# A change to a kernel

A Trainium2 kernel in Tile. Each change is traced through the code before it is run; then its result is given, and at the end why.

## The inputs

From the reference program:

~~~python
D_MODEL = 1024
BATCH = 1
SEQ = 128
DEPTH = 1
DEC_BATCH = 1
DEC_SEQ = 1024
PAST_LEN = 128
GRID_W = 64
D_INNER = 2 * D_MODEL
D_SSD = D_INNER // 2
D_CM = D_INNER - D_SSD
SSD_HEAD_DIM = 64
N_SSD_HEADS = D_SSD // SSD_HEAD_DIM
N_SSD_GROUPS = 4
D_STATE = 128
D_CONV = 5
SSD_CHUNK = 128
CM_CHUNK = 128
N_CM_HEADS = 8
CM_HEAD_DIM = D_CM // N_CM_HEADS
D_FF = 4 * D_MODEL
N_MOD = 6
EPS = 1e-6
D_XBC = D_SSD + 2 * N_SSD_GROUPS * D_STATE
D_IN_PROJ = D_SSD + D_XBC + 2 * N_SSD_HEADS + 2 * D_CM
SPLITS = (D_SSD, D_SSD + D_XBC, D_SSD + D_XBC + 2 * N_SSD_HEADS, D_SSD + D_XBC + 2 * N_SSD_HEADS + D_CM)
kernel_name = "hybrid_ssd_chunkmlp_diffusion_step"
_first_inputs = setup_inputs
_narrow_inputs = setup_inputs
~~~

The reference program's inputs, by name, type and shape:

~~~text
x_prompt: float32 [1, 128, 1024]
x_sample: float32 [1, 1024, 1024]
state_ssd: float32 [1, 1, 2, 16, 64, 128]
c: float32 [1, 1024]
c_ctx: float32 [1024]
w_ada: float32 [1, 1024, 6144]
b_ada: float32 [1, 6144]
norm1_g: float32 [1, 1024]
w_in: float32 [1, 1024, 5152]
conv_w: float32 [1, 5, 2048]
conv_b: float32 [1, 2048]
dt_bias: float32 [1, 2, 16]
A_log: float32 [1, 2, 16]
d_skip: float32 [1, 16]
ssd_norm_g: float32 [1, 1024]
cm_ln_g: float32 [1, 1024]
cm_ln_b: float32 [1, 1024]
cm_w_s: float32 [1, 8, 128, 128]
cm_b_s: float32 [1, 8, 128]
w_out: float32 [1, 2048, 1024]
norm2_g: float32 [1, 1024]
w_ff1: float32 [1, 1024, 4096]
w_ff2: float32 [1, 4096, 1024]
final_norm_g: float32 [1024]
~~~

## The kernel

This version passes the check below. Parts that the changes do not touch are left out, as marked.

~~~python
from contextlib import ExitStack
import concourse.bass as bass
import concourse.tile as tile
from concourse import mybir
from concourse.masks import make_identity
from concourse._compat import with_exitstack
F32 = mybir.dt.float32
F32R = mybir.dt.float32r
AF = mybir.ActivationFunctionType
ALU = mybir.AluOpType
AX = mybir.AxisListType
P = 128
D = 1024
KD = 8
TP = 128
TS = 1024
T = TP + TS
NT = T // P
SL = 384
NS = T // SL
NH = 16
EPS = 1e-6
DFF = 4096
NV = 352
FB = 2
NEG = -1.0e9
_COLS = [("b_ada", 48), ("norm1_g", 8), ("norm2_g", 8), ("ssd_norm_g", 8), ("final_norm_g", 8), ("conv_b", 16),
         ("cm_ln_g", 8), ("cm_ln_b", 8), ("c", 8), ("c_ctx", 8), ("d_skip", 8), ("conv_w", 80)]
NCOL = sum(n for _, n in _COLS)
N_PM = 4
LAG_CONV = 4
Y_WEIGH = 3
Y_ST1 = 1
Y_ST2 = 2
Y_FWD = 1
Y_CHUNK = 2
Y_ADA = 3
AT_ADA = 27
AT_ROW = 8
FIRST = 7
LAG_MIX = 8
LAG_DECAY = 8
AT_N = (9, 14)
M_W2 = 4
AT_C = (1, 4)
AHEAD = 1
LO_DVE = "z"
MATS_AT = (0, 4, 8)
U_AT = (0, 2, 5, 7, 8)
TB = 288
NQ = T // (2 * TB)
NB = DFF // P // 4 - 1
SLOT = ((0, 3), (1, 2))
BANK = {6: 0, 1: 1, 2: 1, 5: 2, 3: 2, 7: 3, 4: 3}
W_OF = {1: 6, 2: 0, 4: 1, 5: 2, 6: 3, 7: 4, 3: 5}
H_OF = {1: 0, 2: 1, 3: 2, 5: 3, 6: 4, 7: 5, 4: 6}
RAW = ((0,1), (1,0), (0, 1))
W0 = (((0, 2),), ((2, 3), (3, 4)), ((4, 6),), ((6, 8),))
KG = ((0, 3), (3, 6), (6, 8))
def cut(c0, c1):
    if c0 < TP < c1:
        return [(c0, TP, 0), (TP, c1, 1)]
    return [(c0, c1, int(c0 >= TP))]
def parts(s):
    return cut(s * SL, (s + 1) * SL)
def scols(s):
    return slice(s * SL, (s + 1) * SL)
def cc(c):
    return slice(c * P + 4, c * P + 4 + P) if c else slice(0, P)
@with_exitstack
def hybrid_layer(ctx, tc, i, y_out, st_out):
    nc = tc.nc
    PS = bass.MemoryType.PSUM
    PE = mybir.EngineType.PE
    cst = ctx.enter_context(tc.tile_pool(name="cst", bufs=1))
    dr = ctx.enter_context(tc.tile_pool(name="dr", bufs=1, space=bass.MemoryType.DRAM))
    held = ExitStack()
    wp = held.enter_context(tc.tile_pool(name="wp", bufs=2, reuse_waits="tile"))
    hp = held.enter_context(tc.tile_pool(name="hp", bufs=6, reuse_waits="tile"))
    pm = held.enter_context(tc.tile_pool(name="pm", bufs=N_PM, space=PS, reuse_waits="tile"))
    pq = held.enter_context(tc.tile_pool(name="pq", bufs=1, space=PS, reuse_waits="tile"))
    stack = ExitStack()
    pools = {}
    def phase(side="left", **sizes):
        nonlocal stack
        stack.close()
        stack = ExitStack()
        for nm in list(pools):
            if nm not in ("x1", "sq", "hid1"):
                del pools[nm]
        for nm, n in sizes.items():
            pools[nm] = stack.enter_context(tc.tile_pool(name=nm, bufs=n, side=side, reuse_waits="tile"))
    def tl(tag, name, shape, dtype=F32):
        return pools[tag].tile([P] + list(shape), dtype, tag=tag, name=name)
    def big(name, shape, dtype=F32):
        return tl("b", name, shape, dtype)
    def med(name, shape=(SL,)):
        return tl("m", name, shape)
    def hpair(name):
        return tuple(hp.tile([P, KD, SL], F32R, tag="h", name=f"{name}{x}") for x in "hl")
    def mps(name="acc", w=SL):
        return pm.tile([P, 512], F32, tag="acc", name=name)[:, :w]
    def bank(tag, name, shape):
        return pq.tile([P] + list(shape), F32, tag=tag, name=name, bufs={"tp": 2, "S": 1, "y": 5 - N_PM}[tag])
    xT_d = dr.tile([NS, P, KD, SL], F32, name="xT_d")
    mix_d = dr.tile([P, KD, T], F32, name="mix_d")
    xc_d = [dr.tile([P, T], F32, name=f"xc_d{k}") for k in range(KD)]
    y_d = [dr.tile([P, 2, T], F32, name=f"y_d{g}") for g in range(4)]
    yz_d = [dr.tile([P, T], F32, name=f"yz_d{k}") for k in range(KD)]
    ycm_d = [dr.tile([P, T], F32, name=f"ycm_d{k}") for k in range(KD)]
    sq_d = dr.tile([P, T], F32, name="sq_d")
    arow_d = dr.tile([NT, 32, P], F32, name="arow_d")
    x1_d = dr.tile([P, KD, T], F32, name="x1_d")
    hid_d = [dr.tile([NQ, 7, P, 2, 2, TB], F32, name=f"hid_d{n}") for n in range(NB)]
    end_d = [[dr.tile([P, 2, 2, TB], F32, name=f"end_d{t}{n}") for n in range(2)] for t in range(2 * NQ)]
    vec = cst.tile([P, NCOL], F32, name="vec")
    nc.sync.dma_start(vec, i["vec"])
    eps_t = cst.tile([P, 1], F32, name="eps_t")
    nc.vector.memset(eps_t, EPS)
    ones = cst.tile([P, P], F32, name="ones")
    nc.vector.memset(ones, 1.0)
    ident = cst.tile([P, P], F32, name="ident")
# ... lines 123 to 128 left out
    def vcols(nm):
        return vec[:, off[nm][0]:off[nm][0] + off[nm][1]]
    def vcol(nm, k):
        return vec[:, off[nm][0] + k:off[nm][0] + k + 1]
    modT = cst.tile([P, 48, 2], F32, name="modT")
    gain1 = cst.tile([P, KD, 2], F32, name="gain1")
    gain2 = cst.tile([P, KD, 2], F32, name="gain2")
    g_half = cst.tile([P, KD], F32, name="g_half")
    dtr, lcol, wst, atot = (cst.tile([P, NT, 32], F32, name=nm) for nm in ("dtr", "lcol", "wst", "atot"))
    def split(hi, lo, src, lo_eng):
        nc.scalar.copy(hi, src)
        lo_eng.tensor_tensor(out=lo, in0=src, in1=hi.bitcast(F32), op=ALU.subtract)
    def wtile(src, name, tag="w", lo_eng=None):
        if tag == "w":
            raw = wp.tile([P, KD, P], F32, tag="raw", name=name + "r", bufs=2)
            hi, lo = (wp.tile([P, KD, P], F32R, tag="w", name=name + x, bufs=4) for x in "hl")
        else:
            raw = tl(tag + "r", name + "r", (KD, P))
            hi, lo = (tl(tag, name + x, (KD, P), F32R) for x in "hl")
        nc.sync.dma_start(raw, src)
        split(hi, lo, raw, lo_eng or nc.gpsimd)
        return hi, lo
    def product(ps, w, act, beside=None):
        wh, wl = w
        ah, al = act
        n = 0
        for k in range(KD):
            for a, b in ((wh, ah), (wh, al), (wl, ah)):
                nc.tensor.matmul(ps, a[:, k, :], b[:, k, :], start=n == 0, stop=n == 3 * KD - 1)
                n += 1
                if beside and n % KD == 0:
                    beside()
    def rms_factor(reds, name):
        w = reds[0].shape[-1]
        ps = mps(name + "p", w)
        for n, r in enumerate(reds):
            nc.tensor.matmul(ps, ones, r, start=n == 0, stop=n == len(reds) - 1)
        rs = med(name + "s", (w,))
        nc.scalar.activation(rs, ps, AF.Sqrt, bias=eps_t, scale=1.0 / D)
        nc.vector.reciprocal(rs, rs)
        return rs
    def modulate(xk, s, gain, sh0, hs, rs, ks=range(KD)):
        c0 = s * SL
        for a, b, v in parts(s):
            r = slice(a - c0, b - c0)
            for k in ks:
                o = med("hn")[:, :b - a]
                nc.vector.scalar_tensor_tensor(out=o, in0=xk[k][:, r], scalar=gain[:, k, v:v + 1], in1=rs[:, r],
                                               op0=ALU.mult, op1=ALU.mult)
                nc.scalar.activation(hs[0][:, k, r], o, AF.Identity, bias=modT[:, sh0 + k, v:v + 1])
                nc.vector.scalar_tensor_tensor(out=hs[1][:, k, r], in0=o, scalar=modT[:, sh0 + k, v:v + 1],
                                               in1=hs[0][:, k, r].bitcast(F32), op0=ALU.add, op1=ALU.subtract)
    phase("right", b=14, vg=4, m=4, xm=2, wa=2, ws=2, tab=1, cond=1, am=1)
    tab = tl("tab", "tab", (320,))
    nc.sync.dma_start(tab, i["sincos"])
    cw = cst.tile([P, 80], F32, name="cw")
    nc.vector.tensor_scalar(out=cw, in0=vcols("conv_w"), scalar1=0.5, scalar2=None, op0=ALU.mult)
    cbh = cst.tile([P, 16], F32, name="cbh")
    nc.vector.tensor_scalar(out=cbh, in0=vcols("conv_b"), scalar1=0.5, scalar2=None, op0=ALU.mult)
    nc.vector.tensor_scalar(out=g_half, in0=vcols("ssd_norm_g"), scalar1=0.5, scalar2=None, op0=ALU.mult)
    cv = tl("cond", "cond", (KD, 32))
    nc.vector.memset(cv, 0.0)
    for v, nm in ((0, "c_ctx"), (1, "c")):
        th = cst.tile([P, KD], F32, name=f"th{v}")
        nc.scalar.activation(th, vcols(nm), AF.Tanh, scale=0.5)
        nc.vector.scalar_tensor_tensor(out=th, in0=th, scalar=1.0, in1=vcols(nm), op0=ALU.add, op1=ALU.mult)
        nc.vector.tensor_scalar(out=cv[:, :, v], in0=th, scalar1=0.5, scalar2=None, op0=ALU.mult)
    loaded = {}
    def first_ada(q):
# ... lines 198 to 222 left out
    def ada(r):
        ps = bank("S", "adaps", (512,))
        for k in range(KD):
            for j2 in range(2):
                wa = tl("wa", "wa", (D,)) if j2 else wp.tile([P, D], F32, tag="raw", name="wa", bufs=2)
# ... lines 228 to 234 left out
        am = wp.tile([P, 512], F32, tag="raw", name="am", bufs=2)
# ... lines 236 to 246 left out
    def mkgain(g, sc0, nm):
        for v in range(2):
            nc.vector.scalar_tensor_tensor(out=g[:, :, v], in0=modT[:, sc0:sc0 + 8, v], scalar=1.0,
                                           in1=vcols(nm), op0=ALU.add, op1=ALU.mult)
    def place(x, k, s, eng):
        for a, b, v in parts(s):
            if v == 0:
                continue
            o = x[:, a - s * SL:b - s * SL].rearrange("p (r c) -> p r c", c=64)
            r0, r1 = (a - TP) // 64, (b - TP) // 64
            if k < 4:
                pos = tab[:, k * 16 + r0:k * 16 + r1].unsqueeze(2).to_broadcast([P, r1 - r0, 64])
            else:
                pos = tab[:, 64 * (k - 3):64 * (k - 2)].unsqueeze(1).to_broadcast([P, r1 - r0, 64])
            eng.tensor_tensor(out=o, in0=o, in1=pos, op=ALU.add)
    def square(x, acc):
        sq = med("sq")
        nc.scalar.activation(sq, x, AF.Square)
        if acc is not None:
            nc.vector.tensor_tensor(out=sq, in0=sq, in1=acc, op=ALU.add)
        return sq
    def first_norm(s):
        acc = None
        if s < 2:
            x = hp.tile([P, KD, SL], F32, tag="h", name=f"x{s}")
# ... lines 272 to 290 left out
    xk, acc = first_norm(0)
    rs = rms_factor([acc], "n")
    wv = []
    def wv_tiles(n):
        for a, b in KG:
            if n == 0 and a < 6:
                wv.append([wp.tile([P, 3, NV], F32R, tag="w", name="wv" + x, bufs=4) for x in "hl"])
            else:
                wv.append([big("wv" + x, (3, NV), F32R) for x in "hl"])
    def load_wv(n, pieces, eng=nc.gpsimd):
        for a, b in pieces:
            wh, wl = wv[3 * n + a // 3]
            r = slice(a % 3, a % 3 + b - a)
            raw = tl("wa", "vraw", (3, NV)) if RAW[n][a % len(RAW[n])] else wp.tile([P, 3, NV], F32, tag="raw", name="vraw", bufs=2)
            raw = raw[:, :b - a, :]
            d = nc.sync.dma_start(raw, i["w_v"][n, :, a:b, :])
            split(wh[:, r, :], wl[:, r, :], raw, eng)
        return d.ins
# ... lines 309 to 313 left out
    def spawn(gen, delay, kind=0):
        work.append([clock[0] + delay, gen, kind])
    def tick():
        clock[0] += 1
        for kind in (0, 1, 2):
            for w in sorted((w for w in work if w[2] == kind), key=lambda w: w[0]):
                if w[0] > clock[0]:
                    break
                d = next(w[1], 0)
                if d == 0:
                    work.remove(w)
                    break
                w[0] = clock[0] + abs(d)
                if d > 0:
                    break
    def wait_for(key):
        while key not in done:
            yield -1
    def v_products(n, k, js, pss, s):
        for j, ps in zip(js, pss):
            tt = slice(j * P, (j + 1) * P)
            a, b = h[s][0][:, k, tt], h[s][1][:, k, tt]
            wh, wl = (x[:, k % 3, :] for x in wv[3 * n + k // 3])
            for e, (x, w) in enumerate(((a, wh), (a, wl), (b, wh))):
                nc.tensor.matmul(ps[:, :NV], x, w, start=k == e == 0, stop=k == KD - 1 and e == 2)
            clock[1] += 3
            if clock[1] >= KD:
                clock[1] -= KD
                tick()
    early_ps = [[mps("vps") for _ in range(3)], [bank("S", "vps", (NV,)), bank("tp", "vps", (NV,)), mps("vps")]]
    row = cst.tile([P, 64 + NH], F32, name="row")
    todo = [(n, k) for q in range(0, KD, 2) for n in range(2) for k in (q, q + 1)]
    t = 0
    for q in range(4):
        for _ in first_ada(q):
            if todo and t >= FIRST:
                n, k = todo.pop(0)
                v_products(n, k, range(3), early_ps[n], 0)
# ... lines 352 to 357 left out
        if q == 0:
            nc.sync.dma_start(row, i["rows"][0].partition_broadcast(P))
        modulate(xk, 0, gain1, 0, h[0], rs, (2 * q, 2 * q + 1))
    with tc.issue_after(latest):
        h.append(hpair("h1"))
        x1 = first_norm(1)
        wv_tiles(2)
# ... lines 365 to 367 left out
    with tc.issue_after(latest):
        nc.sync.dma_start(bsb, i["cm_b_s"][0].partition_broadcast(P))
        nc.sync.dma_start(wsT, i["w_s"])
    def row_sums():
        for q in range(2):
            ps = bank("tp", "rps", (4, P))
            nc.tensor.matmul(ps, ones, wsT[:, 4 * q:4 * q + 4, :], start=True, stop=True)
            for j in range(4):
                k = 4 * q + j
                nc.vector.scalar_tensor_tensor(out=bsb[:, k, :], in0=ps[:, j, :], scalar=vcol("cm_ln_b", k),
                                               in1=bsb[:, k, :], op0=ALU.mult, op1=ALU.add)
            yield 3
    def x_stores():
        for s, x in ((0, xk), (1, x1[0])):
            for k in range(KD):
                nc.sync.dma_start(xT_d[s, :, k, :], x[k])
    def next_norm(s, xk, acc):
        rs = rms_factor([acc], "n")
        modulate(xk, s, gain1, 0, h[s], rs)
        yield 1
    def later_ada():
        yield from ada(1)
        yield from ada(2)
        mkgain(gain2, 32, "norm2_g")
    def mix(s, vgs):
        mv = wp.tile([P, 3, 2], F32, tag="mv", name="mv")
        for j in range(3):
            st6 = wp.tile([P, 2, 6], F32, tag="st6", name="st6")
# ... lines 396 to 398 left out
        rstd = wp.tile([P, 3], F32, tag="rstd", name="rstd")
        nc.scalar.activation(rstd, mv[:, :, 1], AF.Sqrt, bias=eps_t)
        nc.vector.reciprocal(rstd, rstd)
        for j in range(3):
            nc.vector.tensor_scalar(out=vgs[j], in0=vgs[j], scalar1=mv[:, j, 0:1], scalar2=rstd[:, j:j + 1],
                                    op0=ALU.subtract, op1=ALU.mult)
        yield LAG_MIX
        for j in range(3):
            t, vg = 3 * s + j, vgs[j]
            mx = vg.rearrange("p (k q) -> p k q", q=P)
            for q in range(2):
                ps = bank("y" if q else "tp", "cps", (4, P))
                for e in range(4):
                    k = 4 * q + e
                    nc.tensor.matmul(ps[:, e, :], vg[:, k * P:(k + 1) * P], wsT[:, k, :], start=True, stop=True)
                for e in range(4):
                    k = 4 * q + e
# ... lines 416 to 419 left out
    def decay_rates():
        A, t0, t1, t2 = (x.rearrange("p c h -> p (c h)") for x in (dtr, wst, atot, lcol))
        nc.vector.tensor_scalar(out=t0, in0=A, scalar1=-1.0, scalar2=None, op0=ALU.mult)
        nc.vector.tensor_tensor(out=t0, in0=t0, in1=A, op=ALU.min)
        nc.scalar.activation(t1, t0, AF.Exp)
        nc.vector.tensor_scalar(out=t0, in0=t1, scalar1=2.0, scalar2=None, op0=ALU.add)
        nc.vector.reciprocal(t0, t0)
# ... lines 427 to 436 left out
        nc.vector.tensor_tensor(out=t2, in0=t2, in1=A, op=ALU.min)
        nc.scalar.activation(row[:, 32:64], row[:, 32:64], AF.Exp)
        nc.vector.scalar_tensor_tensor(out=atot, in0=wst, scalar=-1.0,
                                       in1=row[:, 32:64].unsqueeze(1).to_broadcast([P, NT, 32]), op0=ALU.mult, op1=ALU.mult)
        tri = med("tri", (2, P))
        for d, sg in ((0, 1), (1, -1)):
            nc.gpsimd.affine_select(out=tri[:, d, :], in_=ones, pattern=[[sg, P]], base=0, channel_multiplier=-sg,
                                    compare_op=ALU.is_ge, fill=0.0)
        yield LAG_DECAY
        def dirs(t, d):
            return t.rearrange("p c (g d e) -> p (c g) d e", d=2, e=4)[:, :, d, :]
        for d in range(2):
            ps = bank("tp", "aps", (4 * NT, 4))
            nc.tensor.matmul(ps, tri[:, d, :], dirs(atot, d), start=True, stop=True)
            nc.vector.tensor_copy(dirs(dtr, d), ps)
            yield 1
        ps = bank("y", "tps", (NT, 32))
        nc.tensor.matmul(ps, ones, atot, start=True, stop=True)
        dec = med("dec")[:, :NT * 32].rearrange("p (c h) -> p c h", h=32)
        nc.vector.tensor_tensor(out=dec, in0=ps, in1=dtr, op=ALU.subtract)
        nc.scalar.activation(dec, dec, AF.Exp)
        nc.vector.tensor_tensor(out=wst, in0=dec, in1=wst, op=ALU.mult)
        nc.scalar.activation(atot, ps, AF.Exp)
        nc.vector.tensor_tensor(out=lcol, in0=lcol, in1=dtr, op=ALU.subtract)
        yield 2
        for c0 in range(0, NT, 3):
            ps = bank("tp", "arp", (3, P))
            for c in range(3):
                nc.tensor.transpose(ps[:32, c, :], dtr[:, c0 + c, :], ident)
            arw = med("arw", (3, P))
            nc.vector.tensor_copy(arw[:32], ps[:32])
            nc.sync.dma_start(arow_d[c0:c0 + 3].rearrange("c h t -> h c t"), arw[:32])
            yield 2
    stream = []
# ... lines 471 to 476 left out
    for s in range(NS):
        vgs = [tl("vg", "vg", (D,)) for _ in range(3)]
        if s + 1 < NS:
            if s:
                h.append(hpair(f"h{s + 1}"))
            with tc.issue_after(latest):
                spawn(next_norm(s + 1, *(first_norm(s + 1) if s else x1)), AT_N[s])
        if s == 0:
            with tc.issue_after(latest):
                x_stores()
        for n in range(3):
            early = s == 0 and n < 2
            for js in ((0, 1, 2),) if early else ((0,), (1,), (2,)):
                pss = early_ps[n] if early else [mps("vps")]
                for k in [k for m, k in todo if m == n] if early else range(KD):
                    v_products(n, k, js, pss, s)
                for j, ps in zip(js, pss):
                    t = 3 * s + j
                    if n == 0:
                        nc.vector.tensor_tensor(out=dtr[:, t, :], in0=ps[:, 0:32], in1=row[:, 0:32], op=ALU.add)
                        nc.scalar.activation(vgs[j][:, 0:NV - 32], ps[:, 32:NV], AF.Gelu_apprx_tanh)
                    else:
                        nc.scalar.activation(vgs[j][:, n * NV - 32:(n + 1) * NV - 32], ps[:, 0:NV], AF.Gelu_apprx_tanh)
            if s == NS - 1 and n == 0:
                spawn(decay_rates(), 0)
        spawn(mix(s, vgs), 0)
    wn = wtile(i["w_in"][stream[0][2]], "wi")
    first = []
    for s in range(NS):
        first.append(mps("ips"))
        product(first[s], wn, h[s], tick)
    while work:
        tick()
    phase("right", xtm=1, mask=1, st=6, M=3, xw=1, xs=6, hf=2, yo=2, cb=1, H=2, B=2, cv=4, xp=2, m=2)
    mask = tl("mask", "mask", (2, P))
    nc.gpsimd.memset(mask, 0.0)
    for d, sg in ((0, 1), (1, -1)):
        nc.gpsimd.affine_select(out=mask[:, d, :], in_=mask[:, d, :], pattern=[[sg, P]], base=0, channel_multiplier=-sg,
                                compare_op=ALU.is_ge, fill=NEG)
    class Group:
        xtm = None
        n_x = 0
    def conv(kind, g, m, xp):
        acc = tl("cv", "cv", (1156,))
        nc.scalar.activation(acc, xp[:, 0:1156], AF.Identity, bias=cbh[:, m:m + 1], scale=cw[:, m:m + 1])
        yield 1
        for k in range(1, 5):
            nc.vector.scalar_tensor_tensor(out=acc, in0=xp[:, k:k + 1156], scalar=cw[:, 16 * k + m:16 * k + m + 1],
                                           in1=acc, op0=ALU.mult, op1=ALU.add)
            yield 1
        nc.scalar.activation(xp[:, 0:1156], acc, AF.Tanh)
        nc.vector.scalar_tensor_tensor(out=acc, in0=xp[:, 0:1156], scalar=1.0, in1=acc, op0=ALU.add, op1=ALU.mult)
        G = groups[g]
        if kind == "B":
            G.BT = acc
            spawn(b_tail(G, g), LAG_CONV)
        elif kind == "C":
            G.CT = acc
            spawn(c_tail(G, g), LAG_CONV)
        else:
            nc.sync.dma_start(xc_d[m][:, 0:TP], acc[:, 0:TP])
# ... lines 538 to 541 left out
    def totm(src, put, gap):
        for c0 in range(0, NT, 4):
            n = min(4, NT - c0)
            ps = bank("tp", "tmp", (4, P))
            for c in range(n):
                nc.tensor.transpose(ps[:, c, :], src[:, cc(c0 + c)], ident)
            put(c0, c0 + n, ps[:, :n, :])
            yield gap
    def b_tail(G, g):
        if g:
            yield from wait_for(("states", g - 1))
        G.Bh, G.Bl = (tl("B", "B" + x, (NT, P), F32R) for x in "hl")
        def put(a, b, ps):
            nc.scalar.copy(G.Bh[:, a:b, :], ps)
            nc.vector.tensor_tensor(out=G.Bl[:, a:b, :], in0=ps, in1=G.Bh[:, a:b, :].bitcast(F32), op=ALU.subtract)
        yield from totm(G.BT, put, 1)
    def c_tail(G, g):
        if g:
            yield from wait_for(("scan", g - 1))
        G.cb = tl("cb", "cb", (NT, P))
        for c0 in range(0, NT, 4):
            n = min(4, NT - c0)
            ps = bank("tp", "cbp", (4, P))
            for c in range(n):
                nc.tensor.matmul(ps[:, c, :], G.BT[:, cc(c0 + c)], G.CT[:, cc(c0 + c)], start=True, stop=True)
            nc.scalar.copy(G.cb[:, c0:c0 + n, :], ps[:, :n, :])
            yield 1
    def x_tail(G, g, e, src):
        if g:
            yield from wait_for(("scan", g - 1))
        if G.xtm is None:
            G.xtm = tl("xtm", "xtm", (NT, 256))
        def put(a, b, ps):
            nc.scalar.copy(G.xtm[:, a:b, e * P:(e + 1) * P], ps)
        yield from totm(src, put, 1)
        G.n_x += 1
        if G.n_x == 2:
            done.add(("x", g))
    def heads(t):
        return t.rearrange("p (h q) -> p h q", q=64)
    def scan(g, G):
        def wcol(t, c, d):
            a = 8 * g + 4 * d
            return t[:, c, a:a + 4].unsqueeze(2).to_broadcast([P, 4, 64])
        yield from wait_for(("x", g))
        Ht = [tl("H", "H", (4, 256)) for _ in range(2)]
        Hb = [Ht[c // 4][:, c % 4, :] for c in range(8)]
        Hf = tl("hf", "Hf", (256,))
        nc.sync.dma_start(Hf, i["state"][g, :, 0, :])
        nc.sync.dma_start(Hb[7], i["state"][g, :, 1, :])
        def weigh(c, d):
            xw = tl("xw", "xw", (256,))
            nc.vector.tensor_tensor(out=heads(xw), in0=heads(G.xtm[:, c, :]), in1=wcol(wst, c, d), op=ALU.mult)
            xh, xl = (tl("xs", "xw" + x, (256,), F32R) for x in "hl")
            split(xh, xl, xw, nc.vector)
            return xh, xl
        def state(c, w, ps):
            xh, xl = w
            for n, (a, b) in enumerate(((G.Bh, xh), (G.Bh, xl), (G.Bl, xh))):
                nc.tensor.matmul(ps, a[:, c, :], b, start=n == 0, stop=n == 2)
        def decay(d, c, a, b):
            nc.gpsimd.tensor_tensor(out=heads(b), in0=heads(a), in1=wcol(atot, c, d), op=ALU.mult)
        def mats(c):
            ap = tl("st", "ap", (8, P))
            nc.sync.dma_start(ap, arow_d[c, 8 * g:8 * g + 8, :].partition_broadcast(P))
            ea = None
            if c:
                ea = tl("st", "ea", (8, P))
                nc.scalar.activation(ea, ap, AF.Exp)
                nc.gpsimd.tensor_tensor(out=ea, in0=ea, in1=G.CT[:, cc(c)].unsqueeze(1).to_broadcast([P, 8, P]), op=ALU.mult)
            nc.vector.tensor_tensor(out=ap.rearrange("p (d e) i -> p d e i", d=2), in0=ap.rearrange("p (d e) i -> p d e i", d=2),
                                    in1=mask.unsqueeze(2).to_broadcast([P, 2, 4, P]), op=ALU.add)
            for e in range(8):
                nc.scalar.activation(ap[:, e, :], ap[:, e, :], AF.Exp, bias=lcol[:, c, 8 * g + e:8 * g + e + 1])
            M = tl("M", "M", (4, P))
            nc.vector.tensor_tensor(out=M, in0=ap[:, 0:4], in1=ap[:, 4:8], op=ALU.add)
            nc.gpsimd.tensor_tensor(out=M, in0=M, in1=G.cb[:, c, :].unsqueeze(1).to_broadcast([P, 4, P]), op=ALU.mult)
            return M, ea
        todo = [(0, 0), (0, 1)] + [(c, 1) for c in range(8, 1, -1)]
        todo += [(c, 0) for c in range(1, 8)]
        ws = [weigh(*todo[n]) for n in range(AHEAD)]
        def weighed(n):
            if n + AHEAD < len(todo):
                ws.append(weigh(*todo[n + AHEAD]))
            return ws[n]
        decay(1, 8, Hb[7], Hb[6])
        yield Y_WEIGH
        ps = None
        nxt = []
        for n, (c, d) in enumerate(todo[:9]):
            if n % 2 == 0:
                ps = bank("S", "Sps", (2, 256))
            state(c, weighed(n), ps[:, n % 2, :])
            if n == 1:
                so = tl("st", "so", (2, 256))
                nc.vector.tensor_copy(so, ps)
                nc.sync.dma_start(st_out[g], so)
            elif n > 1:
                nc.vector.tensor_tensor(out=Hb[c - 2], in0=Hb[c - 2], in1=ps[:, n % 2, :], op=ALU.add)
                if c > 2:
                    decay(1, c - 1, Hb[c - 2], Hb[c - 3])
            if n in MATS_AT:
                nxt.append(mats(len(nxt)))
            yield Y_ST1 if n % 2 == 0 else Y_ST2
        yield 2
        Hn = tl("hf", "Hf", (256,))
        decay(0, 1, Hf, Hn)
        for c in range(NT):
            M, ea = nxt.pop(0)
            if 0 < c < 8:
                ps = bank("S", "Sps", (2, 256))
                state(c, weighed(8 + c), ps[:, 0, :])
                nc.vector.tensor_tensor(out=Hn, in0=Hn, in1=ps[:, 0, :], op=ALU.add)
                if c == 7:
                    done.add(("states", g))
                yield Y_FWD
            if c + len(MATS_AT) < NT:
                nxt.append(mats(c + len(MATS_AT)))
            yp = bank("y", "yp", (2, P))
            for e in range(2):
                ops = []
                for j in range(2):
                    hd = 2 * e + j
                    hc = slice(hd * 64, hd * 64 + 64)
                    o = [(G.xtm[:, c, hc], M[:, hd, :])]
                    if c:
                        o += [(Hb[c - 1][:, hc], ea[:, 4 + hd, :]), (Hf[:, hc], ea[:, hd, :])]
                    ops.append(o)
                n = len(ops[0])
                for q in range(n):
                    for j in range(2):
                        a, b = ops[j][q]
                        nc.tensor.matmul(yp[64 * j:64 * j + 64, e, :], a, b, start=q == 0, stop=q == n - 1,
                                         tile_position=(0, 64 * j), skip_group_check=True)
            yt = tl("yo", "yt", (2, P))
            nc.scalar.copy(yt, yp)
            nc.sync.dma_start(y_d[g][:, :, c * P:(c + 1) * P], yt)
            if 0 < c < 8:
                Hf = Hn
                if c < 7:
                    Hn = tl("hf", "Hf", (256,))
                    decay(0, c + 1, Hf, Hn)
            yield Y_CHUNK
        done.add(("scan", g))
    groups = [Group() for _ in range(4)]
    sqa = None
    for n, (kind, g, m) in enumerate(stream):
        w = wn
        if n + 1 < len(stream):
            wn = wtile(i["w_in"][stream[n + 1][2]], "wi", lo_eng=nc.vector if kind in LO_DVE else nc.gpsimd)
        if kind in "BCx":
            xp = tl("xp", "xp", (1160,))
            nc.gpsimd.memset(xp[:, 0:2], 0.0)
            nc.gpsimd.memset(xp[:, 130:134], 0.0)
            nc.gpsimd.memset(xp[:, 1158:1160], 0.0)
        elif kind == "u":
            mxt = tl("xp", "mxt", (T,))
            nc.sync.dma_start(mxt, mix_d[:, g, :])
        else:
            while ("scan", max(g // 2, 2)) not in done:
                tick()
            yt = tl("xp", "yt", (T,))
            nc.sync.dma_start(yt, y_d[g // 2][:, g % 2, :])
            xt = tl("cv", "xt", (T,))
            nc.sync.dma_start(xt, xc_d[g])
            nc.vector.scalar_tensor_tensor(out=yt, in0=xt, scalar=vcol("d_skip", g), in1=yt, op0=ALU.mult, op1=ALU.add)
            if sqa is None:
                sqa = tl("cv", "sqa", (T,))
        for s in range(NS):
            cs = scols(s)
# ... lines 712 to 716 left out
            if kind in "BCx":
                for a, b, v in parts(s):
                    o = a + 2 if v == 0 else a + 6
                    nc.scalar.copy(xp[:, o:o + b - a], ps[:, a - s * SL:b - s * SL])
            elif kind == "u":
                gu = med("gu")
                nc.scalar.activation(gu, ps, AF.Gelu_apprx_tanh)
                nc.vector.tensor_tensor(out=mxt[:, cs], in0=mxt[:, cs], in1=gu, op=ALU.mult)
            else:
                th = med("th")
                nc.scalar.activation(th, ps, AF.Tanh, scale=0.5)
                nc.vector.scalar_tensor_tensor(out=th, in0=th, scalar=1.0, in1=ps, op0=ALU.add, op1=ALU.mult)
                nc.vector.tensor_tensor(out=yt[:, cs], in0=yt[:, cs], in1=th, op=ALU.mult)
                sq = sqa[:, cs] if g == 0 else med("sq4")
                nc.scalar.activation(sq, yt[:, cs], AF.Square)
                if g:
                    nc.gpsimd.tensor_tensor(out=sqa[:, cs], in0=sqa[:, cs], in1=sq, op=ALU.add)
        if kind in "BCx":
            spawn(conv(kind, g, m, xp), 0, 2)
        elif kind == "u":
            nc.sync.dma_start(ycm_d[g], mxt)
        else:
            nc.sync.dma_start(yz_d[g], yt)
    nc.sync.dma_start(sq_d, sqa)
    region.close()
    stack.close()
    pools.clear()
    pools["sq"] = held.enter_context(tc.tile_pool(name="sq", bufs=2, reuse_waits="tile"))
    pools["x1"] = ctx.enter_context(tc.tile_pool(name="x1", bufs=KD, side="right", reuse_waits="tile"))
    phase("right", a0=2, m=5, rsy=1, w2=4, w2r=2)
    x1 = [tl("x1", "x1", (T,)) for k in range(KD)]
    for k in range(KD):
        nc.sync.dma_start(x1[k].rearrange("p (s t) -> p s t", t=SL), xT_d[:, :, k, :].rearrange("s p t -> p s t"))
    def add_scaled(ps, m, cols, g0):
        for a, b, v in cut(cols.start, cols.stop):
            nc.vector.scalar_tensor_tensor(out=x1[m][:, a:b], in0=ps[:, a - cols.start:b - cols.start],
                                           scalar=modT[:, g0 + m, v:v + 1], in1=x1[m][:, a:b], op0=ALU.mult, op1=ALU.add)
    def out_product(half, m, slices, acts, w):
        for s in slices:
            ps = mps("ops")
            product(ps, w, acts[s])
            add_scaled(ps, m, scols(s), 16)
            if half == 0:
                sumsq(s, xs1[s][m])
    def cm_acts(s, pair):
        ah, al = pair
        for k in range(KD):
            ld = med("ld")
            nc.sync.dma_start(ld, ycm_d[k][:, scols(s)])
            split(ah[:, k, :], al[:, k, :], ld, nc.vector)
        return pair
    def ssd_acts(s, pair):
        ah, al = pair
        for k in range(KD):
            ld = med("ld")
            nc.sync.dma_start(ld, yz_d[k][:, scols(s)])
            nc.gpsimd.tensor_tensor(out=ld, in0=ld, in1=rs_y[:, scols(s)], op=ALU.mult)
            nc.scalar.activation(ah[:, k, :], ld, AF.Copy, scale=g_half[:, k:k + 1])
            nc.vector.scalar_tensor_tensor(out=al[:, k, :], in0=ld, scalar=g_half[:, k:k + 1], in1=ah[:, k, :].bitcast(F32),
                                           op0=ALU.mult, op1=ALU.subtract)
        return pair
    def a0pair(name):
        return tuple(tl("a0", name + x, (KD, SL), F32R) for x in "hl")
    acts = [cm_acts(0, a0pair("c0"))]
    rs_y = tl("rsy", "rs_y", (T,))
    for s0, slices in enumerate(((0,), (1, 2))):
        for m in range(KD):
            out_product(1, m, slices, acts, wtile(i["w_out"][1, m], "wo", "w2" if m % 2 and (s0 or m > M_W2) else "w", nc.vector if m % 2 else nc.gpsimd))
            if s0 == 0 and m in AT_C:
                acts.append(cm_acts(len(acts), hpair(f"c{len(acts)}")))
                if len(acts) == NS:
                    nc.sync.dma_start(rs_y, sq_d)
            if 0 in slices and m >= KD - NS:
                s = m - KD + NS
                r = rs_y[:, scols(s)]
                ps = mps("rps")
                nc.tensor.matmul(ps, ones, r, start=True, stop=True)
                nc.scalar.activation(r, ps, AF.Sqrt, bias=eps_t, scale=0.25 / D)
                nc.vector.reciprocal(r, r)
    xs1 = [[x1[k][:, scols(s)] for k in range(KD)] for s in range(NS)]
    sums = {}
    def sumsq(key, x, eng=nc.vector):
        if key not in sums:
            sums[key] = tl("sq", "red", (x.shape[-1],))
            nc.scalar.activation(sums[key], x, AF.Square)
        else:
            sq = med("sq", (x.shape[-1],))
            nc.scalar.activation(sq, x, AF.Square)
            eng.tensor_tensor(out=sums[key], in0=sums[key], in1=sq, op=ALU.add)
    h2 = []
    def norm2(s):
        rs = rms_factor([sums[s]], "n")
        h2.append(hpair(f"h2{s}"))
        modulate(xs1[s], s, gain2, 24, h2[s], rs)
        for k in range(KD):
            nc.sync.dma_start(x1_d[:, k, scols(s)], x1[k][:, scols(s)])
    acts = [ssd_acts(0, hpair("y0")), ssd_acts(1, a0pair("y1")), ssd_acts(2, hpair("y2"))]
    for s in range(NS):
        for m in range(KD):
            out_product(0, m, (s,), acts, wtile(i["w_out"][0, m], "wo", "w2" if m % 2 else "w"))
            if s and m == 0:
                norm2(s - 1)
    phase(rh=2, m=6)
    first = ExitStack()
    pools["r"] = first.enter_context(tc.tile_pool(name="r", bufs=4, side="right", reuse_waits="tile"))
    def ff1(f, put, w=None, slices=range(NS)):
        w = w or wtile(i["w_ff1"][f], "w1")
        for s in slices:
            ps = mps("fps")
            product(ps, w, h2[s])
            put(s, ps)
    def to_blocks(e, R):
        def put(s, ps):
            for t in range(2 * NQ):
                a, b = max(t * TB, s * SL), min((t + 1) * TB, (s + 1) * SL)
                if a < b:
                    nc.scalar.activation(R[t // 2][:, SLOT[e][t % 2], a - t * TB:b - t * TB], ps[:, a - s * SL:b - s * SL], AF.Relu)
        return put
    def combine(R, n, q):
        b11, b21, b22, t1, t2, t3, t4 = (R[:, j, :] for j in range(7))
        nc.scalar.activation(R[:, 0:4, :], R[:, 0:4, :], AF.Square)
        for o, x, y, op in ((t3, b22, t1, ALU.subtract), (t1, t1, b11, ALU.subtract), (t2, t3, b11, ALU.add), (t4, b21, t2, ALU.subtract)):
            nc.gpsimd.tensor_tensor(out=o, in0=x, in1=y, op=op)
        rh = tl("rh", "rh", (7, TB), F32R)
        split(rh, R.bitcast(F32R), R, nc.vector)
        for z, x in enumerate((rh.bitcast(F32), R)):
            nc.sync.dma_start(hid_d[n // 2][q, :, :, n % 2, z, :].rearrange("j p t -> p j t"), x)
    ring = iter(["x1"] * 8 + ["hid1"] * 7 + ["hid2"] * 3 + (["x1"] * 8 + ["hid1"] * 7 + ["hid2"] * 3) * 8)
    def ringed(name, shape, dtype=F32R):
        return tl(next(ring), name, shape, dtype)
    def w2_load(kb, m, place):
        for e in range(2):
            for f, o in ((0, 6), (1, 0)):
                nc.sync.dma_start(place[e][:, o:o + 2, :], i["w_ff2"][4 * kb + 2 * e + f][:, 2 * m:2 * m + 2, :])
    def w2_combine(F):
        a12, a22, s1, s2, s3, s4, a11, a21 = (F[..., j, :] for j in range(8))
        for o, x, y, op in ((s3, a11, a21, ALU.subtract), (s1, a21, a22, ALU.add), (s2, s1, a11, ALU.subtract), (s4, a12, s2, ALU.subtract)):
            nc.gpsimd.tensor_tensor(out=o, in0=x, in1=y, op=op)
    def hidden(kb, q, js):
        out = {}
        for j in js:
            out[j] = ringed("hid", (2, 2, TB))
            nc.sync.dma_start(out[j].bitcast(F32), hid_d[kb][q, H_OF[j]])
        return out
    SOLE, MORE = (1, 7, 5, 6), (2, 4, 3)
    ORDER = [(js, q) for js in (SOLE, MORE) for q in range(NQ)]
    def first_operands():
        F = [ringed("wf", (8, P), F32) for e in range(2)]
        w2_load(0, 0, F)
        yield
        for js, q in ORDER[:2] + [(MORE[:1], 0)]:
            for j in js:
                h_first[q].update(hidden(0, q, (j,)))
                yield
        for e in range(2):
            w2_combine(F[e])
            w_first[0][e], w_first[1][e] = (ringed("w2" + x, (7, P)) for x in "hl")
            split(w_first[0][e], w_first[1][e], F[e][:, 0:7, :], nc.vector)
# ... lines 875 to 877 left out
    for n in range(2 * NB):
        R = [tl("r", "r", (7, TB)) for _ in range(NQ)]
# ... lines 880 to 894 left out
    pools["hid1"] = ctx.enter_context(tc.tile_pool(name="hid1", bufs=7, side="right", reuse_waits="tile"))
    for n in range(4):
        def put(s, ps):
            fa, fh = med("fa"), tl("m", "fh", (SL,), F32R)
            nc.scalar.activation(fa, ps, AF.Relu)
            nc.scalar.activation(fa, fa, AF.Square)
            split(fh, fa.bitcast(F32R), fa, nc.vector)
            for z, x in enumerate((fh.bitcast(F32), fa)):
                for t in range(2 * NQ):
                    a, b = max(t * TB, s * SL), min((t + 1) * TB, (s + 1) * SL)
                    if a < b:
                        nc.sync.dma_start(end_d[t][n // 2][:, n % 2, z, a - t * TB:b - t * TB], x[:, a - s * SL:b - s * SL])
# ... lines 907 to 916 left out
    pf = banks.enter_context(tc.tile_pool(name="pf", bufs=2, space=PS, reuse_waits="tile"))
    phase(wf1=1, wr1=2, x=1, fin=6, hid2=3, wf0=1, wr0=2, acc=8)
    acc = [[tl("acc", "acc", (7, TB)) for _ in range(NQ)] for _ in range(4)]
    def w2_blocks(kb, m):
        F = tl(f"wf{m % 2}", "wf", (2, 8, P))
        w2_load(kb, m, (F[:, 0], F[:, 1]))
        w2_combine(F)
        wh, wl = (tl(f"wr{m % 2}", "w2" + x, (2, 7, P), F32R) for x in "hl")
        for e in range(2):
            split(wh[:, e], wl[:, e], F[:, e, 0:7, :], nc.vector)
        return [[wh[:, 0], wh[:, 1]], [wl[:, 0], wl[:, 1]]]
    def products(ps, js, w, h, first):
        for j in js:
            n = 0
            for e in range(2):
                for wz, hz in ((0, 0), (0, 1), (1, 0)):
                    nc.tensor.matmul(ps[:, BANK[j], :TB], w[wz][e][:, W_OF[j], :], h[j][:, e, hz, :], start=first and n == 0, stop=n == 5,
                                     skip_group_check=True)
                    n += 1
    def evict(o, ps, fresh):
        if fresh:
            return nc.scalar.copy(o, ps).ins
        return nc.vector.tensor_tensor(out=o, in0=o, in1=ps, op=ALU.add).ins
    def slot(m, t):
        return acc[m // 2][t // 2][:, ((4, 5), (6, 3))[m % 2][t % 2], :]
    def assemble(m, q):
        A = acc[m][q]
# ... lines 944 to 947 left out
        nc.sync.dma_start(x[:, 0, :], x1_d[:, 2 * m + 1, c + TB:c + 2 * TB])
        nc.gpsimd.tensor_tensor(out=A[:, 0], in0=A[:, 0], in1=A[:, 1], op=ALU.add)
        nc.gpsimd.tensor_tensor(out=A[:, 3], in0=A[:, 3], in1=A[:, 2], op=ALU.add)
        behind = yield
        with tc.issue_after(behind):
            nc.vector.tensor_tensor(out=A[:, 5:7], in0=A[:, 5:7], in1=A[:, 0:1].to_broadcast([P, 2, TB]), op=ALU.add)
            nc.vector.tensor_tensor(out=A[:, 3], in0=A[:, 3], in1=A[:, 0], op=ALU.add)
        for e in range(2):
            for t in range(2):
                o, t0 = slot(2 * m + e, 2 * q + t), (2 * q + t) * TB
                for a, b, v in cut(t0, t0 + TB):
                    r = slice(a - t0, b - t0)
                    nc.scalar.activation(o[:, r], o[:, r], AF.Copy, scale=modT[:, 40 + 2 * m + e, v:v + 1])
        nc.gpsimd.tensor_tensor(out=A[:, 3:7], in0=A[:, 3:7], in1=x, op=ALU.add)
        yield
    todo = []
    def put_together(behind):
        if todo:
            todo.pop(0).send(behind)
    units = [(kb, m) for kb in range(NB) for m in range(4)]
    w_next = w_first
    for n, (kb, m) in enumerate(units):
        w = w_next
        if n + 1 < len(units):
            w_next = w2_blocks(*units[n + 1])
        if m == 0:
# ... lines 974 to 976 left out
        pss = [pf.tile([P, 4, 512], F32, tag="u", name="ups") for _ in range(NQ)]
        for js, q in ORDER:
            products(pss[q], js, w, hs[q], js is SOLE)
            last = evict(*((acc[m][q][:, 0:4, :], pss[q][:, 0:4, :TB]) if js is SOLE else (acc[m][q][:, 4:7, :], pss[q][:, 1:4, :TB])), kb == 0)
            if kb == NB - 1 and (js, q) == ORDER[2]:
                g = assemble(m, 0)
                next(g)
                todo.append(g)
        if kb == NB - 1 and m:
            put_together(last)
    banks.close()
    pl = ctx.enter_context(tc.tile_pool(name="pl", bufs=6, space=PS, reuse_waits="tile"))
    pn = ctx.enter_context(tc.tile_pool(name="pn", bufs=2, space=PS, reuse_waits="tile"))
    ws, fs = [], [[None, None] for t in range(2 * NQ)]
    def f_load(t, n):
        fs[t][n] = ringed("f", (2, 2, TB))
        nc.sync.dma_start(fs[t][n].bitcast(F32), end_d[t][n])
    for n in range(4):
        raw = tl(f"wf{n % 2}", "wl", (KD, P))
        nc.sync.dma_start(raw, i["w_ff2"][4 * NB + n])
        ws.append([ringed("w" + x, (KD, P)) for x in "hl"])
        split(*ws[n], raw, nc.vector)
        if n % 2:
            f_load(0, n // 2)
# ... lines 1001 to 1004 left out
    def final(t, c0, c1, reds):
        cols = slice(c0, c1)
        ps = pn.tile([P, 512], F32, tag="n", name="nps")[:, :c1 - c0]
        for n, r in enumerate(reds):
            nc.tensor.matmul(ps, ones, r[:, cols], start=n == 0, stop=n == len(reds) - 1)
        rs = tl("fin", "rs", (c1 - c0,))
        nc.scalar.activation(rs, ps, AF.Sqrt, bias=eps_t, scale=1.0 / D)
        nc.vector.reciprocal(rs, rs)
        for m in range(KD):
            x = slot(m, t)[:, cols]
            if m not in early:
                nc.vector.scalar_tensor_tensor(out=x, in0=x, scalar=vcol("final_norm_g", m), in1=rs, op0=ALU.mult, op1=ALU.mult)
            else:
                nc.gpsimd.tensor_tensor(out=x, in0=x, in1=rs, op=ALU.mult)
            (nc.scalar if t == 2 * NQ - 1 and m % 2 else nc.sync).dma_start(y_out[m, :, t * TB + c0:t * TB + c1], x)
    behind = None
    for t in range(2 * NQ):
        red = tl("fin", "red", (TB,))
        for m in range(KD):
            ps = pl.tile([P, 512], F32, tag="l", name="lps")[:, :TB]
            k = 0
            for n, (wh, wl) in enumerate(ws):
                for a, z in ((wh, 0), (wh, 1), (wl, 0)):
                    nc.tensor.matmul(ps, a[:, m, :], fs[t][n // 2][:, n % 2, z, :], start=k == 0, stop=k == 11)
                    k += 1
            o = slot(m, t)
            for a, b, v in cut(t * TB, (t + 1) * TB):
                r = slice(a - t * TB, b - t * TB)
                last = nc.vector.scalar_tensor_tensor(out=o[:, r], in0=ps[:, r], scalar=modT[:, 40 + m, v:v + 1], in1=o[:, r],
                                                      op0=ALU.mult, op1=ALU.add).ins
            sq = red if m == 0 else tl("fin", "sq", (TB,))
            nc.scalar.activation(sq, o, AF.Square)
            if 0 < m < KD - 1 or (m and t < 2 * NQ - 1):
                nc.gpsimd.tensor_tensor(out=red, in0=red, in1=sq, op=ALU.add)
            if m in early:
                nc.scalar.activation(o, o, AF.Copy, scale=vcol("final_norm_g", m))
            if t == 0 and m == 0:
                put_together(last)
            if t < 2 and m in (1, 5):
                g = assemble(2 * t + m // 4, 1)
                next(g)
                todo.append(g)
            if t < 2 and m in (3, 7):
                put_together(last)
            if m == 2 and t:
                final(t - 1, 0, TB, [behind])
        behind = red
    for c in range(0, TB, TB // 2):
        final(2 * NQ - 1, c, c + TB // 2, [red, sq])
    stack.close()
def _positions():
    import numpy as np
    nf = D // 4
    omega = (np.float32(1.0) / (np.float32(10000.0) ** (np.arange(nf, dtype=np.float32) / np.float32(nf)))).astype(np.float32)
    ar = np.arange(16, dtype=np.float32)[:, None] * omega
    ac = np.arange(64, dtype=np.float32)[:, None] * omega
    a = np.concatenate([np.sin(ar), np.cos(ar)], 1).astype(np.float32).T.reshape(4, P, 16)
    b = np.concatenate([np.sin(ac), np.cos(ac)], 1).astype(np.float32).T.reshape(4, P, 64)
    return np.concatenate([a.transpose(1, 0, 2).reshape(P, 64), b.transpose(1, 0, 2).reshape(P, 256)], 1)
def _layout(x):
    import numpy as np
    def fcol(a):
        return a.reshape(-1, P).T
    def wcols(w, cols):
        w = w[:, cols].reshape(KD, P, -1, P)
        return w.transpose(2, 1, 0, 3)
    def gde(a):
        return a.reshape(a.shape[:-1] + (2, 4, 4)).swapaxes(-3, -2).reshape(a.shape)
    w = {k: v[0] for k, v in x.items() if k not in ("c_ctx", "final_norm_g")}
    tok = np.concatenate([x["x_prompt"][0], x["x_sample"][0]], 0)
    vecs = {nm: fcol(x[nm] if nm in ("c_ctx", "final_norm_g") else w[nm].reshape(-1)) for nm, _ in _COLS if nm != "d_skip"}
    vecs["d_skip"] = fcol(np.repeat(w["d_skip"], 64))
# ... lines 1077 to 1079 left out
    return {
# ... lines 1081 to 1089 left out
        "w_in": wcols(win, order),
        "w_out": np.stack([wcols(w["w_out"][:D], slice(None)), wcols(w["w_out"][D:], slice(None))]),
        "w_ff1": wcols(w["w_ff1"], slice(None)),
        "w_ff2": w["w_ff2"].reshape(DFF // P, P, KD, P),
        "sincos": _positions(),
    }
_OUTS = [("y", (KD, P, T)), ("state", (4, P, 512))]
def kernel(**inputs):
# ... lines 1098 to 1104 left out
    for name, a in _layout({k: _np.asarray(v) for k, v in inputs.items()}).items():
        a = _np.ascontiguousarray(a)
        arrays[f"in_{name}_dram"] = a
        args[name] = nc.dram_tensor(f"in_{name}_dram", a.shape, _mybir.dt.from_np(a.dtype), kind="ExternalInput").ap()
    outs = [nc.dram_tensor(f"out_{nm}_dram", shape, F32, kind="ExternalOutput").ap() for nm, shape in _OUTS]
# ... lines 1110 to 1112 left out
    y = r["out_y_dram"].reshape(D, T).T
    st = r["out_state_dram"].reshape(4, P, 2, 4, 64).transpose(2, 0, 3, 4, 1)
    return (_np.ascontiguousarray(y[:TP])[None], _np.ascontiguousarray(y[TP:])[None],
            _np.ascontiguousarray(st).reshape(1, 1, 2, NH, 64, P))
~~~

## The check

Each version is built for the chip and then run in the instruction-level simulator with its race detector on. The run must end, and the outputs must be finite and agree with the reference within bounds. A version can fail by a data race, a semaphore race, a deadlock, NaN or inf, wrong values, a read of memory that it has not written, or a refusal by the build. The simulator fills memory that was never written with NaN and refuses most reads of bytes that still belong to an earlier tile. Tile gives a tile its slot at its first write; tiles of one tag take their slots in the order in which the code first writes them, while other ready work may be reordered; a deadlock over slots is found when the kernel is built.

## Change 1, to the kernel above

~~~diff
--- before.py
+++ after.py
@@ -27,7 +27,7 @@
 _COLS = [("b_ada", 48), ("norm1_g", 8), ("norm2_g", 8), ("ssd_norm_g", 8), ("final_norm_g", 8), ("conv_b", 16),
          ("cm_ln_g", 8), ("cm_ln_b", 8), ("c", 8), ("c_ctx", 8), ("d_skip", 8), ("conv_w", 80)]
 NCOL = sum(n for _, n in _COLS)
-N_PM = 4
+N_PM = 3
 LAG_CONV = 4
 Y_WEIGH = 3
 Y_ST1 = 1
@@ -507,7 +507,7 @@
         product(first[s], wn, h[s], tick)
     while work:
         tick()
-    phase("right", xtm=1, mask=1, st=6, M=3, xw=1, xs=6, hf=2, yo=2, cb=1, H=2, B=2, cv=4, xp=2, m=2)
+    phase("right", xtm=1, mask=1, st=4, M=3, ea=4, xs=6, hf=2, yo=2, cb=1, H=2, B=2, cv=4, xp=2, m=2)
     mask = tl("mask", "mask", (2, P))
     nc.gpsimd.memset(mask, 0.0)
     for d, sg in ((0, 1), (1, -1)):
@@ -590,10 +590,12 @@
         nc.sync.dma_start(Hf, i["state"][g, :, 0, :])
         nc.sync.dma_start(Hb[7], i["state"][g, :, 1, :])
         def weigh(c, d):
-            xw = tl("xw", "xw", (256,))
-            nc.vector.tensor_tensor(out=heads(xw), in0=heads(G.xtm[:, c, :]), in1=wcol(wst, c, d), op=ALU.mult)
             xh, xl = (tl("xs", "xw" + x, (256,), F32R) for x in "hl")
-            split(xh, xl, xw, nc.vector)
+            for e in range(4):
+                q, x = slice(64 * e, 64 * e + 64), 8 * g + 4 * d + e
+                nc.scalar.activation(xh[:, q], G.xtm[:, c, q], AF.Copy, scale=wst[:, c, x:x + 1])
+                nc.vector.scalar_tensor_tensor(out=xl[:, q], in0=G.xtm[:, c, q], scalar=wst[:, c, x:x + 1], in1=xh[:, q].bitcast(F32),
+                                               op0=ALU.mult, op1=ALU.subtract)
             return xh, xl
         def state(c, w, ps):
             xh, xl = w
@@ -606,9 +608,10 @@
             nc.sync.dma_start(ap, arow_d[c, 8 * g:8 * g + 8, :].partition_broadcast(P))
             ea = None
             if c:
-                ea = tl("st", "ea", (8, P))
-                nc.scalar.activation(ea, ap, AF.Exp)
-                nc.gpsimd.tensor_tensor(out=ea, in0=ea, in1=G.CT[:, cc(c)].unsqueeze(1).to_broadcast([P, 8, P]), op=ALU.mult)
+                ea = tl("ea", "ea", (4, P))
+                for j in range(2):
+                    nc.sync.dma_start(ea[64 * j:64 * j + 64], arow_d[c, 8 * g + j:8 * g + 8:2, :].partition_broadcast(64))
+                nc.scalar.activation(ea, ea, AF.Exp)
             nc.vector.tensor_tensor(out=ap.rearrange("p (d e) i -> p d e i", d=2), in0=ap.rearrange("p (d e) i -> p d e i", d=2),
                                     in1=mask.unsqueeze(2).to_broadcast([P, 2, 4, P]), op=ALU.add)
             for e in range(8):
@@ -659,22 +662,21 @@
                 nxt.append(mats(c + len(MATS_AT)))
             yp = bank("y", "yp", (2, P))
             for e in range(2):
-                ops = []
                 for j in range(2):
                     hd = 2 * e + j
-                    hc = slice(hd * 64, hd * 64 + 64)
-                    o = [(G.xtm[:, c, hc], M[:, hd, :])]
-                    if c:
-                        o += [(Hb[c - 1][:, hc], ea[:, 4 + hd, :]), (Hf[:, hc], ea[:, hd, :])]
-                    ops.append(o)
-                n = len(ops[0])
-                for q in range(n):
-                    for j in range(2):
-                        a, b = ops[j][q]
-                        nc.tensor.matmul(yp[64 * j:64 * j + 64, e, :], a, b, start=q == 0, stop=q == n - 1,
-                                         tile_position=(0, 64 * j), skip_group_check=True)
+                    nc.tensor.matmul(yp[64 * j:64 * j + 64, e, :], G.xtm[:, c, hd * 64:hd * 64 + 64], M[:, hd, :], start=True, stop=True,
+                                     tile_position=(0, 64 * j), skip_group_check=True)
             yt = tl("yo", "yt", (2, P))
             nc.scalar.copy(yt, yp)
+            if c:
+                yq = bank("y", "yq", (2, 2, P))
+                for d, H in ((1, Hb[c - 1]), (0, Hf)):
+                    for e in range(2):
+                        nc.tensor.matmul(yq[:, d, e, :], H[:, e * P:(e + 1) * P], G.CT[:, cc(c)], start=True, stop=True)
+                ed = ea.rearrange("p (d e) i -> p d e i", d=2)
+                nc.vector.tensor_tensor(out=ed, in0=yq, in1=ed, op=ALU.mult)
+                for d in (1, 0):
+                    nc.gpsimd.tensor_tensor(out=yt, in0=yt, in1=ed[:, d], op=ALU.add)
             nc.sync.dma_start(y_d[g][:, :, c * P:(c + 1) * P], yt)
             if 0 < c < 8:
                 Hf = Hn
@@ -1046,7 +1048,7 @@
                 todo.append(g)
             if t < 2 and m in (3, 7):
                 put_together(last)
-            if m == 2 and t:
+            if m == 4 and t:
                 final(t - 1, 0, TB, [behind])
         behind = red
     for c in range(0, TB, TB // 2):
~~~

### Trace

1. The hunks in order.
   - `N_PM` goes from 4 to 3. This changes tag `acc` in `pm` and the count `5 - N_PM` of tag `y` in `pq`.
   - The phase drops `xw=1`, sets `st=4` and adds `ea=4`.
   - `weigh` writes `xh`, `xl` directly in four 64-column pieces, from `G.xtm` and `wst`.
   - `mats` fills a (4, P) `ea` by two DMAs from `arow_d`, then Exp. The multiply by `G.CT` is gone.
   - The scan output keeps only the M product in `yp`. The state terms go to a new `yq` in tag `y`, are scaled by `ea` and added to `yt`.
   - The late `final(t - 1, ...)` moves from `m == 2` to `m == 4`.

2. PSUM total: `acc` 3 + `tp` 2 + `S` 1 + `y` 2 = 8 banks. Before it was 4 + 2 + 1 + 1 = 8. `yq` is (2, 2, P) = 512 fp32 = 2048 bytes, one bank exactly.

3. Does any place hold more than three `acc` tiles? `early_ps` does: three `mps("vps")` in row 0 and one in row 1. `todo` runs (0,0), (0,1), (1,0), (1,1), (0,2), ... At (1,0), j = 2, the fourth tile makes its first write with all three slots occupied. It needs one row-0 tile released.
   - A row-0 tile is released after its eight k steps and its readers, `nc.vector.tensor_tensor(out=dtr[:, t, :] ...)` and the Gelu into `vgs[j]`.
   - Those k steps read `h[0]` and `wv`. The readers need `row` and a `vg` slot (4 slots, 3 used). Nothing there reads the fourth tile or a later `acc` tile.
   - The (0,2) matmuls belong to tiles that already hold slots, so they are ready work and may be scheduled ahead of the blocked matmul, unless the left-out lines fix the order of the matmuls. The tag order still holds, since the next `acc` tile comes after the fourth.
   - Result: a delay, not a cycle, on the printed lines. `first_ada`, which feeds `modulate`, is left out; which PSUM tag it uses is not visible.

4. Other `acc` holders. `first` keeps three `ips` tiles across `while work: tick()`. The printed generators still able to run there (`mix`, `decay_rates`) take `tp` and `y`. `ada` takes `S` in its printed line, and its middle is left out. `next_norm(2)` was needed by the `v_products` of s = 2, so its tile comes before `first`. Later, `ff1` and `out_product` hold one `ps` at a time.

5. `weigh`. Operands: ScalarE `AF.Copy` with a [P, 1] scale `wst[:, c, x:x + 1]`, the form `ssd_acts` uses with `g_half`. VectorE then computes `xtm * wst - xh` with all inputs in SBUF starting at partition 0.
   - Index: x = 8g + 4d + e, e = 0..3. `wcol` started at 8g + 4d over four heads of 64. For g = 3, d = 1, e = 3, x = 31, inside 32.
   - q covers 0..255, so `xh` and `xl` are wholly written before `state` reads them.
   - VectorE reads `xh` after ScalarE wrote it. That is a tile dependency, and Tile supplies the wait. No remaining line names `xw` as a pool.

6. `st` and `ea` counts. The old pools took 6 × 4096 + 1024 = 25600 bytes; the new ones take 4 × 4096 + 4 × 2048 = 24576, a decrease. `st` now holds `ap` and `so` only, and each `ap` dies once its `M` is formed.
   - `ea` at trip c: `ea(c)`, c+1 and c+2 waiting in `nxt`, and c+3 made by `mats(c + 3)`. That is four tiles in four slots.
   - First trip: `mats(0)` makes none, and `if c:` skips its use. Last trips: at c = 5 `mats(8)` is made, at c = 6 no more.
   - `M` has four such tiles in three slots. `M(3)` waits for `M(0)`'s reader `yp(0)`, which needs nothing from `M(3)`. The `st` change adds no hold to that.

7. Contents of `ea`. `arow_d[c, 8 * g + j:8 * g + 8:2, :]` gives rows 8g + j + {0, 2, 4, 6}: four rows for j = 0 and also for j = 1 (1, 3, 5, 7). Read as (d e), row 4d + 2e + j is direction d, head 2e + j. It lands on partitions 64j..64j+63. The two DMAs cover all 128 partitions before Exp. `arow_d` comes from the last loop of `decay_rates`, finished by `while work`. The broadcast source repeats, which a DMA source may.

8. Contents of `yq`. `H[:, e * P:(e + 1) * P]` holds heads 2e and 2e+1, 64 columns each, so output partition 64j + q is head 2e + j. The moving operand is `G.CT[:, cc(c)]`, state by token. The result is H^T C before scaling. The old code multiplied C by exp(a_i) per token and head, which factors out of the contraction over state. `ed[:, 1]` scales the `Hb[c - 1]` term and `ed[:, 0]` the `Hf` term, as `ea[4 + hd]` and `ea[hd]` did. Finite exponents stay the same.

9. Flags in the shared bank: four `start=True, stop=True` matmuls to disjoint 128-column ranges. The Trainium skill's PSUM page says `first_mm` clears bits over the bank, not data. No group stays open across another's start, so earlier ranges keep their values. The same holds for `yp`, where e = 0 and e = 1 are now single-matmul groups. Its two column tiles write different quadrants.

10. Operand rules: the VectorE multiply has `in0=yq` in PSUM and `in1=ed` in SBUF, one PSUM input. GpSimd then adds `ed[:, d]` into `yt`, both SBUF. `yt` is first written by `nc.scalar.copy(yt, yp)` in full. The two adds both update `yt`, and the store follows them in program order, so Tile orders them. GpSimd cores stay on their own partitions.

11. Does the longer life of `G.CT` close a cycle on `cv=4`? CT(g) now lives until `yq` of c = 8. Meanwhile BT, CT and two x tiles of g+1 may want slots, five in all. The fifth waits for CT(g), whose release needs only scan g: tags `S`, `y`, `st`, `ea`, `M`, `xs`, `H`, `hf`, `yo`. In this phase only scans write those tags, and scan g takes nothing from group g+1. For z steps, `xt` follows `("scan", 2)`; CT(3) and `sqa` leave two slots for turnover.

12. `Hf` with two `hf` slots: at trip c the new `Hn` takes the slot of the old `Hf`, whose last reader, `yq(c)`, is written just before. For c = 8, `Hf` is the tile finished at c = 7 and `Hb[7]` is the loaded state. Tag `y` alternates `yp` and `yq`, each evicted without needing the next.

13. `final` at m = 4: `behind` stays alive two steps longer. `fin` then sees red(t-1), red(t), four `sq` and `rs`, seven names in six slots. The first `sq` is freed by the GpSimd add into `red`, which does not read `rs`. `slot(m, t - 1)` is complete after t-1, and the q = 1 assembles touch only t = 2 and 3, before those columns are finalised.

14. Weighing. The riskiest place is the fourth early `acc` tile with three slots. It is closed by the row-0 evictions, which depend on nothing behind it; the unseen `first_ada` and `ada` lines leave some doubt. The riskiest new access is the stepped `arow_d` read into half the partitions of `ea`, closed by the head indexing 4d + 2e + j matching `yq`. The forecast is a pass; if not, a slot deadlock found at build.

Verdict before the run: it passes the check (chance of passing: 80 in 100).

### Result

The version deadlocked.

~~~text
DeadlockException: Deadlock detected!
Tile vps_232 (needed by I-406, InstMatmult from kernel.py::338) is waiting for a slot of tag 'acc' of pool 'pm' (bufs=3); all of that tag's slots are held by vps_227, vps_228, vps_229.
Tile wvh_601 (needed by I-609, InstTensorCopy from kernel.py::139) is waiting for a slot of tag 'b' of pool 'b' (bufs=14); all of that tag's slots are held by wa_409, wa_424, wa_472, wa_487, wa_502, wa_517, wvh_271, wvh_277, wvh_279, wvh_281, wvl_272, wvl_278, wvl_280, wvl_282.
Tile xm_859 (needed by I-860, InstDMACopy from kernel.py::281) is waiting for a slot of tag 'xm' (without tag= or offset=, a tile's tag is its name) of pool 'xm' (bufs=2); all of that tag's slots are held by xm_846, xm_852.
Tile wa_1046 (needed by I-1047, InstDMACopy from kernel.py::229) is waiting for a slot of tag 'raw' of pool 'wp' (bufs=2); all of that tag's slots are held by vraw_607, vraw_615.
Tile wa_1113 (needed by I-1114, InstDMACopy from kernel.py::229) is waiting for a slot of tag 'wa' (without tag= or offset=, a tile's tag is its name) of pool 'wa' (bufs=2); all of that tag's slots are held by vraw_611, wa_1050.
If the tiles on a line above must be live at the same time, raise bufs= for their tag or give some of them another tag.
  line 1112, in kernel: with _tile.TileContext(nc) as tc:
~~~

## Trying a fix

The message's first line has vps_232 without a slot of `acc` (bufs=3), held by vps_227, vps_228 and vps_229. `early_ps` makes three `mps("vps")` in row 0 and a fourth in row 1; `N_PM = 3` leaves none for it. `todo` reaches (1, 0) after (0, 1), while row 0 still needs k = 2 to 7. Step 3 called this a delay, but the last four of those steps need later `modulate` results, hence later `first_ada` rounds; their matmuls likely queue behind I-406 through left-out ordering, since six `wa` tiles still hold slots of `b`. The `b`, `xm`, `raw` and `wa` lines are likely consequences. The fourth accumulator needs a bank free throughout the early products. The change moved exactly one from `acc` to `y`, so row 1 takes it there; `N_PM = 3` and two `y` slots for `yq` remain.

~~~diff
--- before.py
+++ after.py
@@ -341,5 +341,5 @@
                 clock[1] -= KD
                 tick()
-    early_ps = [[mps("vps") for _ in range(3)], [bank("S", "vps", (NV,)), bank("tp", "vps", (NV,)), mps("vps")]]
+    early_ps = [[mps("vps") for _ in range(3)], [bank("S", "vps", (NV,)), bank("tp", "vps", (NV,)), bank("y", "vps", (NV,))]]
     row = cst.tile([P, 64 + NH], F32, name="row")
     todo = [(n, k) for q in range(0, KD, 2) for n in range(2) for k in (q, q + 1)]
~~~

The six early accumulators now take three `acc`, one `S`, one `tp` and one `y` slot, so none waits. One `y` slot stays free, as many as before the change, and row 1 is evicted before `mix(0)` is spawned. The total stays at eight banks and NV = 352 columns fit one. What remains is a later slot deadlock that this one hid, such as `G.CT` held longer in `cv`, or a value fault in the new scan. A pass is likely. Chance of passing: 80 in 100.

The patched version passed the check.

The run confirms that moving row 1's last `mps("vps")` to tag `y` cures the build's deadlock, and that no later slot fault or wrong value shows in the check; the patched version was not run on a chip. `N_PM = 3` and the rest of the change stay. The early products give up the second `y` slot until row 1 is evicted. That later matmuls queue behind I-406 was a guess at left-out lines, and the run does not test it.

## Why change 1 failed

The deciding rule, that a tile whose tag has no free slot waits for one, is in the message. The count of accumulators comes from `early_ps` and `todo`: every one is opened before the first row's k = 7 products, and only the evictions that follow those products release the first slots. Before the change `N_PM = 4` gave each `mps` tile of `early_ps` its own slot, so the fourth did not have to wait for row 0. What kept row 0 from finishing while the fourth waited is not in the printed lines.

On a chip. The build stops while the instructions are being ordered, so no program exists and nothing reaches a chip.

The trace in hindsight. Step 3 went wrong. It found the fourth accumulator and the three slots, then closed by letting the (0,2) matmuls overtake: "so they are ready work and may be scheduled ahead of the blocked matmul". That these matmuls belong to tiles that already hold slots did not show that they may overtake, nor that row 0 could finish: it still had six k steps to go, of which the last four need the remaining `first_ada` and `modulate` work, partly left out. The deadlock shows that row 0 could not be finished and evicted while the fourth tile waited. A constant cut below the number of tiles opened before any closes should have stayed an open fault.

Step 14 repeated the error by calling the place "closed by the row-0 evictions", which themselves come after the blocked matmul in the code. The steps on `ea`, `yq`, `cv` and `fin` concern code later than the early products, where the ordering in the failing build stopped. The patched version keeps all those edits and passes the check, though no run tested any of them alone.

To carry over. When a change lowers the slot count of a PSUM tag, count the accumulators opened before the first one closes. If the next first write comes before the closing matmuls in the code, the closing matmuls and everything they need must be able to run while it waits; where some of those lines cannot be seen, a deadlock stays possible.
